# A change to a kernel

A Trainium2 kernel in raw Bass. Each change is traced through the code before it is run; then its result is given, and at the end why.

## The inputs

From the reference program:

~~~python
D_MODEL = 2048
BATCH = 1
SEQ = 256
DEPTH = 1
DEC_BATCH = 8
DEC_SEQ = 4
PAST_LEN = 1024
PAGE_SIZE = 128
A_HEADS = 8
A_DQK = 128
A_DV = 256
A_QK_W = A_HEADS * A_DQK
A_V_W = A_HEADS * A_DV
A_CHUNK = 64
GATE_CAP = 15.0
B_HEADS = 16
B_Q_LORA = 512
B_KV_LORA = 512
B_NOPE = 128
B_ROPE = 64
B_QK = B_NOPE + B_ROPE
B_V = 128
ROPE_THETA = 10000.0
Q_BLOCK = 128
ATTN_SCALE = B_QK ** -0.5
D_FF = 5632
CONV_W = 3
EPS = 1e-6
IN_SPLITS = (A_QK_W, A_QK_W, A_V_W, A_V_W, A_HEADS, A_HEADS, B_Q_LORA, B_KV_LORA, B_ROPE, D_MODEL, D_MODEL)
D_IN = sum(IN_SPLITS)
kernel_name = 'hybrid_mlstm_mla_convffn_step'
~~~

The reference program's inputs, by name, type and shape:

~~~text
x_prompt: float32 [1, 256, 2048]
x_sample: float32 [8, 4, 2048]
cache_kv_latent: float32 [1, 80, 128, 512]
cache_k_rope: float32 [1, 80, 128, 64]
state_mlstm_C: float32 [1, 8, 8, 128, 256]
state_mlstm_n: float32 [1, 8, 8, 128]
state_mlstm_m: float32 [1, 8, 8]
state_conv: float32 [1, 8, 2, 11264]
page_table: int32 [8, 8]
g_attn_norm: float32 [1, 2048]
w_in: float32 [1, 2048, 11344]
b_gates: float32 [1, 16]
g_q_a: float32 [1, 512]
w_uq: float32 [1, 512, 16, 192]
g_qk_nope_q: float32 [1, 128]
g_qk_rope_q: float32 [1, 32]
g_kv_a: float32 [1, 512]
w_uk: float32 [1, 512, 16, 128]
w_uv: float32 [1, 512, 16, 128]
g_qk_nope_k: float32 [1, 128]
g_qk_rope_k: float32 [1, 32]
g_mlstm_out: float32 [1, 2048]
w_branch_a: float32 [1, 2048, 2048]
w_branch_b: float32 [1, 2048, 2048]
w_out: float32 [1, 2048, 2048]
g_ffn_norm: float32 [1, 2048]
w_up: float32 [1, 2048, 11264]
w_conv: float32 [1, 3, 11264]
b_conv: float32 [1, 11264]
w_down: float32 [1, 5632, 2048]
~~~

## The kernel

This version passes the check below. Parts that the changes do not touch are left out, as marked.

~~~python
from contextlib import ExitStack
import math
import numpy as np
import concourse.bass as bass
from concourse import mybir
F32 = mybir.dt.float32
F32R = mybir.dt.float32r
I32 = mybir.dt.int32
ALU = mybir.AluOpType
ACT = mybir.ActivationFunctionType
AX = mybir.AxisListType
P = 128
D = 2048
KC = D // P
S_P, NB, S_S = 256, 8, 4
N_S = NB * S_S
T = S_P + N_S
TILES = [(0, 128), (128, 128), (256, 32)]
PAST, PAGE = 1024, 128
NPG = PAST // PAGE
NPOOL = 80
AH, DQK, DV = 8, 128, 256
BH, QL, KVL, NOPE, ROPE, BV = 16, 512, 512, 128, 64, 128
# ... lines 24 to 28 left out
FC = FF // P
# ... lines 30 to 36 left out
class At:
    def __init__(self, c, step=0, i=None):
        self.c, self.step, self.i = c, step, i
    def __add__(self, k):
        return At(self.c + k, self.step, self.i)
    def __sub__(self, k):
        return self + (-k)
    def of(self, mul=1, add=0):
        if self.i is None:
            return self.c * mul + add
        return self.i * (self.step * mul) + (self.c * mul + add)
    def div(self, n, add=0, mul=1):
        if self.i is None:
            return (self.c // n + add) * mul
        return self.i * (self.step // n * mul) + (self.c // n + add) * mul
    def mod(self, n):
        return self.c % n
def need(eng, sem, value):
    if isinstance(value, int) and value < 1:
        return
    eng.wait_ge(sem, value)
class Own:
    def __init__(self, sem):
        self.sem, self.count = sem, At(0)
# ... lines 61 to 70 left out
def constants():
# ... lines 72 to 107 left out
    half = ROPE // 2
# ... lines 109 to 124 left out
def build(nc, A, O):
    ctx = ExitStack()
    def sb(stack, name, shape, dt=F32):
        return stack.enter_context(nc.sbuf_tensor(name, shape, dt))
    def lasting(name):
        return ctx.enter_context(nc.semaphore(name))
    phase_sems = []
    def sem(name):
        phase_sems.append(nc.alloc_semaphore(name=name))
        return phase_sems[-1]
# ... lines 135 to 137 left out
        phase_sems.clear()
    table, where, table2, where2 = constants()
# ... lines 140 to 146 stand in the diff
    nm_dram = nc.dram_tensor("nm_scratch", (AH, T), F32, kind="Internal").ap()
    xnL_dram = nc.dram_tensor("xnL_scratch", (P, KC, T), F32, kind="Internal").ap()
    with ctx:
        bank = [ctx.enter_context(nc.psum_tensor(f"bank{i}", [P, 512], F32)) for i in range(8)]
        cst = sb(ctx, "cst", [P, table.shape[1]])
        vec = sb(ctx, "vec", [P, 60])
        gate_tok = sb(ctx, "gate_tok", [P, 3, 2 * AH])
        stage = sb(ctx, "stage", [P, 4, KC * P])
        XB, WB = 4 * KC * T, 8 * KC * P
        xnH = sb(ctx, "xnH", [P, KC, T], F32R)
        xnL = sb(ctx, "xnL", [P, KC, T], F32R)
# ... lines 158 to 160 left out
        def arena(name, shape, at, dt=F32):
            assert at + 4 * math.prod(shape[1:]) <= 2 * XB + 2 * WB
            return nc.alloc_sbuf_tensor_at(name, shape, dt, offset=ARENA + at)
# ... lines 164 to 171 left out
        n_all = sb(ctx, "n_all", [P, AH + NB * AH])
        def C(name, rows=None):
            o, r, n = where[name]
            return cst[0:(rows or r), o:o + n]
        ident = C("ident")
        ones = C("ones")
        eps = C("eps")
        G_ATTN, G_FFN, G_ML, G_QA, G_KVA, G_NQ, G_NK, G_RQ, G_RK = 0, 16, 32, 48, 52, 56, 57, 58, 59
# ... lines 180 to 182 left out
        def store(eng, dst, src, add=1):
# ... lines 184 to 194 left out
        w_landed = [lasting(f"w_landed{s}") for s in range(4)]
        w_hi = lasting("w_hi")
        w_lo = lasting("w_lo")
        w_done = lasting("w_done")
        z_free = [lasting(f"z_free{s}") for s in range(4)]
        def w_load(sp, n, view, col, width=P, k0=0, kc=KC):
# ... lines 201 to 204 left out
        def split_hi(act, n, width=P, kc=KC):
            need(act, w_landed[n.mod(4)], n.div(4, 1, 16))
            need(act, w_done, n.of(1, -1))
            a = stage[:, n.mod(4), :].rearrange("p (k m) -> p k m", m=P)[:, 0:kc, 0:width]
            h = ws["hi"][:, n.mod(2), :].rearrange("p (k m) -> p k m", m=P)[:, 0:kc, 0:width]
            act.activation(h, a, ACT.Copy).then_inc(w_hi, 1)
        def split_lo(dve, n, width=P, kc=KC):
            need(dve, w_hi, n.of(1, 1))
            a = stage[:, n.mod(4), :].rearrange("p (k m) -> p k m", m=P)[:, 0:kc, 0:width]
            h = ws["hi"][:, n.mod(2), :].rearrange("p (k m) -> p k m", m=P)[:, 0:kc, 0:width]
            lo = ws["lo"][:, n.mod(2), :].rearrange("p (k m) -> p k m", m=P)[:, 0:kc, 0:width]
            dve.tensor_tensor(lo, a, h.bitcast(F32), ALU.subtract).then_inc(w_lo, 1)
# ... lines 217 to 232 left out
        ws = {"hi": w_hi_t, "lo": w_lo_t}
# ... lines 234 to 275 left out
        def page_load(sp, b, j, slot, free=None):
# ... lines 277 to 294 left out
        class Norm:
# ... lines 296 to 340 left out
            def low(self, dve, c):
                dve.wait_ge(nm["hi"], self.h0 + c + 1)
                dve.tensor_tensor(self.L[:, c, :], self.buf["y"][:, c % 2, :], self.H[:, c, :].bitcast(F32), ALU.subtract).then_inc(nm["lo"], 1)
        Norm.calls = 0
        splits = [0]
        def norm(buf, src, nch, gain, psum, H=None, L=None):
# ... lines 347 to 356 left out
        with ExitStack() as heads:
            x_reg = sb(heads, "x_reg", [P, 3 * D])
            cp = sb(heads, "cp", [P, table2.shape[1]])
            rows = sb(heads, "gain_rows", [60, P])
            cqT = sb(heads, "cqT", [P, LC, T])
            zkr = sb(heads, "zkr", [W0, T])
# ... lines 363 to 369 stand in the diff
            rot = sb(heads, "rot", [P, 4, 3, h2])
            xT_reg = sb(heads, "xT_reg", [P, KC * T])
            assert DEAD + 4 * (16 * BLK + 8 * XKEY) <= nc.sbuf_base - 4 * HB * T
            ckvT = sb(heads, "ckvT", [P, LC, T])
            c_tok = sb(heads, "c_tok", [P, 3, KVL])
            vv = arena("vv", [P, 2, BH * BV], 0)
            KT = arena("KT", [P, BH, S_P], XB)
# ... lines 377 to 382 left out
            kr2 = arena("kr2", [P, T], 2 * XB + WB + 14464)
            rq = sb(heads, "rq", [P, 2, BH])
            mx = sb(heads, "mx_p", [P, 4, 2])
            sums = sb(heads, "sums_p", [P, 4, 2])
            t2_, s_sb = rb, rc[:, 0:S_P]
# ... lines 388 to 394 stand in the diff
            smp = xT_reg[:, 6 * T:6 * T + BH * N_S].rearrange("p (h s) -> p h s", h=BH)
            cqH, cqL = (nc.alloc_sbuf_tensor_at(x, [P, LC, T], F32R, offset=raw_at + i * 4 * LC * T)[:] for i, x in enumerate(("cqH", "cqL")))
            sqc = c_tok[:].rearrange("p t c -> p (t c)")[:, 0:LC * T].rearrange("p (k t) -> p k t", k=LC)
            uk2 = arena("uk2", [P, KVL], XB + BH * S_P * 4)
            uk3 = arena("uk3", [P, KVL], BH * S_P * 4)
# ... lines 400 to 412 left out
            kv_s = O["kv_latent_s"][0].rearrange("b s c -> (b s) c")
# ... lines 414 to 422 stand in the diff
            kg_t, kg_z, kg_ev, kg_m, kg_r, kg_d = (sem("kg_" + x) for x in ("t", "z", "ev", "m", "r", "d"))
# ... lines 424 to 426 left out
            s_ev, s_t, s_rt, s_rc, m_half, m_sum, m_rt, m_rc, m_q, m_sh, m_qr = (
                sem("s_" + x) for x in ("ev", "t", "rt", "rc", "mhalf", "msum", "mrt", "mrc", "mq", "msh", "mqr"))
            r_t, r_sq, r_sum, r_ss, ct_t, ct_ev = (
                sem("kr_" + x) for x in ("t", "sq", "sum", "ss", "ctt", "ctev"))
            k_mm, k_sq, k_smp, k_sum, k_add, k_rt, k_rc, k_new, k_nadd, k_nrt = (
                sem("k_" + x) for x in ("mm", "sq", "smp", "sum", "add", "rt", "rc", "new", "nadd", "nrt"))
# ... lines 433 to 435 left out
            e_s, e_sc, e_sm, e_mx, e_ex, e_rc, e_nm, e_t, e_tev, e_o, e_oev = (
                sem("e_" + x) for x in ("s", "sc", "sm", "mx", "ex", "rc", "nm", "t", "tev", "o", "oev"))
# ... lines 438 to 444 left out
            def uq_part(which, p):
                return ws[which][:, (p + 1) % 2, 0:LC * GW].rearrange("p (k m) -> p k m", k=LC)
            with nc.Block() as blk:
                @blk.sync
# ... lines 449 to 463 stand in the diff
                            return
                        need(sp, w_lo, n - 3)
                        slot = stage[:, 0, :].rearrange("p (k m) -> p k m", m=P)
                        sp.dma_start(slot[:, :, 0:ROPE], w_in_v[:, :, O_KR:O_KR + ROPE]).then_inc(w_landed[0], 16)
# ... lines 468 to 470 left out
                    sp.dma_start(cst[:, NID:], table_dram[:, NID:]).then_inc(cst_in, 16)
                    small(2)
                    small(3)
                    sp.dma_start(cp[:], table2_dram).then_inc(cp_in, 16)
                    sp.dma_start(page[:], A["page_table"].rearrange("b j -> (b j)").rearrange("(o n) -> o n", o=1)).then_inc(page_in, 16)
# ... lines 476 to 484 left out
                    def chunk(i):
# ... lines 486 to 490 left out
                                           (uv_v, (i - VCH) * 512, 512))
# ... lines 492 to 499 stand in the diff
                    sp.dma_start(xnL_dram, xnL[:].bitcast(F32)).then_inc(xL_out, 16)
                    chunk(6)
                    sp.wait_ge(x_H, KC)
                    sp.dma_start(xnH_dram, xnH[:].bitcast(F32)).then_inc(xH_out, 16)
# ... lines 504 to 531 left out
                            read(VCH + 3)
                            uk_again(1)
# ... lines 534 to 567 stand in the diff
                            mm = pe.matmul(bank[n][:, 0:T], ws["lo"][:, n, k * P:(k + 1) * P], xnH[:, k, :], start=False, stop=k == KC - 1)
                        mm.then_inc(w_done, 1)
                    def latent_sums(i, b):
                        for c in range(LC):
                            pe.wait_ge(z_free[c], i + 1)
                            mm = pe.matmul(b[:, 0:T], ones, sqc[:, c, :], start=c == 0, stop=c == LC - 1)
                        mm.then_inc(a_sum, 1)
                    pe.wait_ge(vec_in, 1)
# ... lines 576 to 582 stand in the diff
                        pe.wait_ge(uq_hi, p + 1)
                        pe.wait_ge(uq_lo, p + 1)
# ... lines 585 to 590 left out
                        for a in range(2):
                            h = 2 * p + a
                            if h < 4:
                                pe.wait_ge(z_free[(h + 1) % 4], 3 if h == 3 else 2)
                            else:
                                pe.wait_ge(q_sq, h - 3)
                            cols = slice(a * NOPE, (a + 1) * NOPE)
# ... lines 598 to 608 left out
                    def squares(p):
# ... lines 610 to 615 left out
                        for a in range(2):
                            h = 2 * p + a
                            g, j = h % 4, h // 4
                            at = slice(a * ROPE, (a + 1) * ROPE)
                            mm = pe.matmul(bank[7][g * N_S:(g + 1) * N_S, 0:S_P], onecol[at, 31 - j:63 - j], sqr[at, p % 2, 0:S_P], start=False, stop=j == 3)
# ... lines 621 to 627 stand in the diff
                    for p in range(PAIRS):
                        queries(p)
                        if p == 0:
                            latent_sums(1, bank[5])
                            pe.wait_ge(z_free[0], 3)
                            for t, (t0, n) in enumerate(TILES):
                                tr = pe.transpose(bank[6][0:n, t * W0:(t + 1) * W0], zkr[:, t0:t0 + n], ident[0:W0, 0:W0])
                            tr.then_inc(kg_t, 1)
# ... lines 636 to 648 left out
                    def flip(h):
# ... lines 650 to 654 left out
                        for k in range(LC):
                            tr = pe.transpose(bank[2 + h % 2][:, k * P:(k + 1) * P], w_[:, k, h % 4 * P:(h % 4 + 1) * P], ident)
# ... lines 657 to 666 left out
                    def absorbed(j):
                        pe.wait_ge(u_ab, j + 1)
                        need(pe, u_h, LC * j)
                        for k in range(LC):
                            tr = pe.transpose(bank[7][:, k * P:(k + 1) * P], ab[:, j % 2, k * P:(k + 1) * P], ident)
# ... lines 672 to 678 left out
                    def latent_rows(t):
                        need(pe, ct_ev, t)
                        t0, n = TILES[t]
                        for k in range(LC):
                            tr = pe.transpose(bank[7][0:n, k * P:(k + 1) * P], ckvT[:, k, t0:t0 + n], ident)
# ... lines 684 to 776 left out
                    def turn_p(h):
# ... lines 778 to 781 left out
                        for d in range(3):
                            tr = pe.transpose(bank[6][:, d * P:(d + 1) * P], sm[:, h % 4, d * P:(d + 1) * P], ident)
                        tr.then_inc(e_t, 1)
                    def values(h):
# ... lines 786 to 790 left out
                        cols = slice(h * BV, (h + 1) * BV)
# ... lines 792 to 812 left out
                        step(p)
# ... lines 814 to 845 stand in the diff
                        act.wait_ge(w_done, 8 + min(p, 1))
                        need(act, c_done, p - 1)
                        w_ = chunk_of(p, GW).rearrange("p k (a e) -> p k a e", a=2)
                        h_ = uq_part("hi", p)
# ... lines 850 to 853 left out
                    def root(i, b):
                        act.wait_ge(a_sum, i + 1)
                        need(act, a_n, LC * i)
                        act.activation(rc[:], b[:, 0:T], ACT.Sqrt, scale=1.0 / QL, bias=eps).then_inc(a_rt, 1)
# ... lines 858 to 879 left out
                    uq_high(0)
# ... lines 881 to 887 stand in the diff
                            act.wait_ge(q_mm, h + 1)
                            act.activation(qT[:, h, :], bank[(h + 1) % 4][:, 0:T], ACT.Copy, scale=gq[:, 0:1])
                            need(act, q_ind, p - 1)
                            need(act, q_smp, 3 * (p - 1))
                            act.activation(sqq[:, h % 4, :], bank[(h + 1) % 4][:, 0:T], ACT.Square).then_inc(q_sq, 1)
# ... lines 893 to 895 left out
                        act.activation(y[:, p % 2, :], bank[4 + p % 2][:, 0:T], ACT.Copy, scale=gq[:, 1:2]).then_inc(q_ra, 1)
                        act.activation(sqr[:, p % 2, :], bank[4 + p % 2][:, 0:T], ACT.Square).then_inc(q_rsq, 1)
# ... lines 898 to 917 left out
                    def key_root(i):
                        act.wait_ge(k_add, i + 1)
                        x_ = rkb[:, 2 * i:2 * i + 2, :]
# ... lines 921 to 975 left out
                    def exps(h):
                        act.wait_ge(e_mx, 2 * h + 2)
                        for t, (c0, c1) in enumerate(((0, P), (P, 3 * P))):
                            act.activation(sm[:, h % 4, c0:c1], sm[:, h % 4, c0:c1], ACT.Exp, bias=mx[:, h % 4, t:t + 1],
                                           accum_out=sums[:, h % 4, t:t + 1]).then_inc(e_ex, 1)
# ... lines 981 to 1013 left out
                        out(2 * p)
# ... lines 1015 to 1020 stand in the diff
                            pool.wait_ge(q_sq, h + 1)
# ... lines 1022 to 1028 left out
                    for m, g in enumerate((2, 0, 1)):
# ... lines 1030 to 1033 left out
                        pool.tensor_tensor(t1, b12, b11, ALU.subtract).then_inc(uk_diff, 1)
                        pool.tensor_tensor(t3, b22, b12, ALU.subtract).then_inc(uk_diff, 1)
                        pool.wait_ge(uk_diff, 4 * m + 1)
                        pool.tensor_tensor(t2, b22, t1, ALU.subtract).then_inc(uk_diff, 1)
                        pool.wait_ge(uk_diff, 4 * m + 3)
                        pool.tensor_tensor(t4, b21, t2, ALU.subtract).then_inc(uk_diff, 1)
                @blk.vector
                def _(dve):
                    dve.memset(rows[:], 0.0).then_inc(rows_zero, 1)
# ... lines 1043 to 1071 stand in the diff
                        dve.wait_ge(a_rc, i + 1)
                        for c in range(LC):
                            dve.scalar_tensor_tensor(dst[:, c, :], dst[:, c, :], vec[:, gain + c:gain + c + 1], rc[:], ALU.mult, ALU.mult).then_inc(a_n, 1)
                    def uq_low(p):
# ... lines 1076 to 1081 left out
                        dve.tensor_tensor(l_[:, :, 2 * NOPE:].rearrange("p k (a e) -> p k a e", a=2), w_[:, :, :, NOPE:],
                                          h_[:, :, 2 * NOPE:].rearrange("p k (a e) -> p k a e", a=2).bitcast(F32), ALU.subtract).then_inc(uq_lo, 1)
# ... lines 1084 to 1208 left out
        with ExitStack() as ph:
            NJ = NPG + 1
            HQ = BH * S_S
# ... lines 1212 to 1317 left out
            MT = spare[0:AH, 992:992 + 2 * T].rearrange("p (x t) -> p x t", x=2)
# ... lines 1319 to 1844 left out
                    def low(b, i, op):
                        if i >= PR:
                            b, i = b + 1, i - PR
                        pool.wait_ge(a_hi, b.of(7 * PR, 7 * i + op + 1))
                        need(pool, a_lo, b.of(7 * PR, 7 * i + op))
                        pool.tensor_tensor(lat[:, op, 1, :], latents(op), lat[:, op, 0, :].bitcast(F32), ALU.subtract).then_inc(a_lo, 1)
# ... lines 1851 to 2213 left out
        GATES = 8
# ... lines 2215 to 2223 left out
        with ExitStack() as ph:
# ... lines 2225 to 2244 left out
            n_tr = sb(ph, "n_tr", [AH + NB * AH, P])
# ... lines 2246 to 2267 left out
            with nc.Block() as blk:
# ... lines 2269 to 2295 left out
                def _(pe):
                    def step(h, j):
                        a = h.mod(2)
                        if j == 0:
                            read_out(pe, h, 2)
                            need(pe, H["csu"], h.of(NB))
                            for t in range(3):
                                tr = pe.transpose(bank[4][:, t * P:(t + 1) * P], kT_[:, a, t * P:(t + 1) * P], ident)
                            tr.then_inc(H["t"], 1)
                            for t in range(3):
                                tr = pe.transpose(bank[5][:, t * P:(t + 1) * P], vT_[:, 0, t * P:(t + 1) * P], ident)
                            tr.then_inc(H["t"], 1)
                        if j == 1:
                            pe.wait_ge(H["kw"], h.of(3, 3))
                            read_out(pe, h, 3)
                            for t in range(3):
                                tr = pe.transpose(bank[4][:, t * P:(t + 1) * P], vT_[:, 1, t * P:(t + 1) * P], ident)
# ... lines 2313 to 2342 left out
                        if j >= 4:
# ... lines 2344 to 2350 left out
                            for g in range(4):
                                at = slice(g * N_S, (g + 1) * N_S)
                                mm = pe.matmul(bank[4 + g][:, 0:DVE_], km[at, i, :], vt[at, 2, 0:DVE_], start=True, stop=True)
# ... lines 2354 to 2368 stand in the diff
                        a = h.mod(2)
                        z = bank[n.mod(4)][:, 0:T]
# ... lines 2371 to 2461 left out
                def _(dve):
                    def step(h, j):
# ... lines 2464 to 2518 left out
                        if j >= 4:
                            dve.wait_ge(H["cs"], h.of(2, j - 3))
                            for g in range(4):
                                b = 4 * (j - 4) + g
                                c_ = Cs[:, a, b, :]
                                dve.scalar_tensor_tensor(c_, c_, decb[:, b, col], bank[4 + g][:, 0:DVE_], ALU.mult, ALU.add).then_inc(H["csu"], 1)
                        if j == 5:
                            dve.wait_ge(H["csu"], h.of(NB, NB))
                            dve.tensor_copy(n_all[:, AH:].rearrange("p (b h) -> p b h", h=AH)[:, :, col].rearrange("p b o -> p (b o)"),
                                            Cs[:, a, :, DV:].rearrange("p b o -> p (b o)")).then_inc(H["ncp"], 1)
                    def heads_(h, n, blocks, chain):
                        for j in range(steps(h)):
# ... lines 2531 to 2536 stand in the diff
                    dve.memset(dn[:], 1.0).then_inc(H["one"], 1)
                    dve.memset(ssm[:], 1.0).then_inc(H["one"], 1)
                    dve.wait_ge(H["one"], 3)
# ... lines 2540 to 2547 stand in the diff
        N_U = N_O + KC
        def chunk(t, c):
            return t[:, bass.ds(c.of(), 1), :].rearrange("p o t -> p (o t)")
        def out_load(sp, c, m):
            w_load(sp, c + (N_O + m), wo_v, c.of(P, m * P))
# ... lines 2553 to 2575 left out
        with nc.Block() as blk:
            @blk.sync
            def _(sp):
# ... lines 2579 to 2590 left out
            def _(pe):
# ... lines 2592 to 2624 left out
                def high(q):
                    act.wait_ge(b_a, q.of(1, 1))
                    act.activation(chunk(haH, q), chunk(hT, q), ACT.Copy).then_inc(b_h, 1)
# ... lines 2628 to 2639 left out
            def _(dve):
# ... lines 2641 to 2657 left out
                def low(q):
                    dve.wait_ge(b_h, q.of(1, 1))
                    dve.tensor_tensor(chunk(haL, q), chunk(hT, q), chunk(haH, q).bitcast(F32), ALU.subtract).then_inc(b_l, 1)
# ... lines 2661 to 2677 left out
        CR = 2 * NB + CW + 1
        QF = 2 * FC // 8
# ... lines 2680 to 2683 left out
        cv = sb(ctx, "cv", [P, 2 * FC, CR + 2])
        axH = sb(ctx, "axH", [P, NX, T], F32R)
# ... lines 2686 to 2691 stand in the diff
        acc = sqs[:, 2, :]
        sg = sb(ctx, "sg_f", [P, 2, CE])
        a32 = sb(ctx, "a32", [P, 2, T])
        rb = sb(ctx, "rb_f", [P, T])
# ... lines 2696 to 2702 stand in the diff
        c_t, c_ev, c_out, y_t, y_ev, y_out, y_last, y_mid = (sem(x) for x in ("cv_t", "cv_ev", "cv_out", "y_t", "y_ev", "y_out", "y_last", "y_mid"))
        y_p = O["y_prompt"][0].rearrange("(t p) d -> p t d", p=P)
# ... lines 2705 to 2738 left out
        with nc.Block() as blk:
            @blk.sync
            def _(sp):
                def rows(q):
                    need(sp, r_t, q - 1)
                    cols = slice(q * QF * P, (q + 1) * QF * P)
                    sp.dma_start(rin[0:2 * NB, q % 2, :], A["state_conv"][0].rearrange("b r f -> (b r) f")[:, cols]).then_inc(rin_in[q % 2], 16)
                    sp.dma_start(rin[2 * NB:2 * NB + CW, q % 2, :], A["w_conv"][0][:, cols]).then_inc(rin_in[q % 2], 16)
                    sp.dma_start(rin[CR - 1:CR, q % 2, :], A["b_conv"][:, cols]).then_inc(rin_in[q % 2], 16)
                rows(0)
                rows(1)
                for c in range(KC):
# ... lines 2751 to 2753 left out
                        out_load(sp, At(c + 4), 0)
# ... lines 2755 to 2761 stand in the diff
                for g in range(2):
                    def up(j, beyond=False):
                        for m in range(4):
                            if j.i is None and j.c == GRP - 2:
# ... lines 2766 to 2776 left out
                for t, s in ((0, y_last), (1, y_mid), (2, y_last)):
                    n = TILES[t][1]
                    cols = slice((KC - 2) * P, KC * P)
# ... lines 2780 to 2785 left out
            def _(pe):
                def rows(q):
                    pe.wait_ge(rin_in[q % 2], 48 * (q // 2 + 1))
                    need(pe, r_ev, q - 3)
                    for k in range(QF):
                        tr = pe.transpose(bank[4 + q % 4][:, k * CR:(k + 1) * CR], rin[:, q % 2, k * P:(k + 1) * P], ident[0:CR, 0:CR])
# ... lines 2792 to 2798 left out
                def first_block(n):
# ... lines 2800 to 2802 left out
                    for k in range(KC):
                        pe.wait_ge(n_L, k + 1)
                        hi = ws["hi"][:, n.mod(2), k * P:(k + 1) * P]
# ... lines 2806 to 2877 left out
                def high(c):
                    n = At(N_O + c)
                    act.wait_ge(z_free[n.mod(4)], n.div(4, 1))
                    act.activation(xnH[:, c, :], hT[:, c, :], ACT.Copy, scale=vec[:, G_FFN + c:G_FFN + c + 1]).then_inc(n_H, 1)
                    need(act, n_acc, c - 1)
                    act.activation(sqs[:, c % 2, :], hT[:, c, :], ACT.Square).then_inc(n_sq, 1)
# ... lines 2884 to 2953 left out
            def _(pool):
# ... lines 2955 to 2964 left out
                for g in range(2):
                    def up(j, beyond=False):
                        for m in range(4):
                            n, u = up_at(g, j, m), up_count(g, j, m)
                            kind, a = m % 2, m // 2
# ... lines 2970 to 2988 left out
            def _(dve):
# ... lines 2990 to 2997 stand in the diff
                                             ALU.mult, ALU.subtract).then_inc(n_L, 1)
# ... lines 2999 to 3004 stand in the diff
                added(KC - 1)
                low(KC - 1)
                split_lo(dve, At(N_U + 1))
                dve.wait_ge(n_rt, 1)
                dve.reciprocal(rb[:], rb[:]).then_inc(n_r, 1)
                dve.wait_ge(u_zero, 1)
                dve.wait_ge(n_r, 1)
                for g in range(2):
                    def up(j, beyond=False):
                        for m in range(4):
                            n, u = up_at(g, j, m), up_count(g, j, m)
                            kind, a = m % 2, m // 2
# ... lines 3017 to 3081 left out
~~~

## The check

Each version is built for the chip and then run in the instruction-level simulator with its race detector on. The run must end, and the outputs must be finite and agree with the reference within bounds. A version can fail by a data race, a semaphore race, a deadlock, NaN or inf, wrong values, a read of memory that it has not written, or a refusal by the build. The simulator fills memory that was never written with NaN and refuses most reads of bytes that still belong to an earlier tile. The race detector takes semaphore waits and drains, with what follows from them, as order. Queue order serves between TensorE's matmuls and transposes, except in the row-tile case below; on another engine it does not order a compute instruction's write after an earlier compute instruction's read, whatever the distance. It also counts as data races, when nothing orders them, two engines on one PSUM bank and 32-partition quadrant, reads included; two matmuls from different row tiles of one tiling mode into one bank and quadrant; and two Pool instructions in which different Q7 cores both read or both write the same 16 partitions, the cores being counted from each operand's start partition. A wait on an engine's compute instruction covers its earlier compute instructions. Most reads of SBUF or PSUM bytes last written under another tensor's name are refused, padding included.

## Change 1, to the kernel above

~~~diff
--- before.py
+++ after.py
@@ -140,7 +140,8 @@
     NID = 2 * P + 1
     table_dram = nc.inline_tensor(table, "shape_tables").ap()
     table2_dram = nc.inline_tensor(table2, "turn_tables").ap()
-    xT_dram = nc.dram_tensor("xT_scratch", (P, KC, T), F32, kind="Internal").ap()
+    x_dram = nc.dram_tensor("x_scratch", (T, D), F32, kind="Internal").ap()
+    x_quads = x_dram.rearrange("(b i) d -> i b d", i=32)
     hb_dram = nc.dram_tensor("hb_scratch", (P, BH, S_P), F32, kind="Internal").ap()
     hbs_dram = nc.dram_tensor("hbs_scratch", (P, BH, N_S), F32, kind="Internal").ap()
     xnH_dram = nc.dram_tensor("xnH_scratch", (P, KC, T), F32, kind="Internal").ap()
@@ -363,7 +364,7 @@
             y = sb(heads, "y_x", [P, 2, T])
             rw = sb(heads, "rw", [P, 3 * P])
             rb = sb(heads, "rb", [P, T])
-            ssx = sb(heads, "ssx", [P, 3])
+            ssx = sb(heads, "ssx", [P, 6])
             rc = sb(heads, "rc", [P, T])
             gq = sb(heads, "gq", [P, 2])
             krg = sb(heads, "krg", [P, 3, W0])
@@ -388,7 +389,10 @@
             x_tok = x_reg[:].rearrange("p (t d) -> p t d", t=3)
             qT = x_reg[:, 0:BH * T].rearrange("p (h t) -> p h t", h=BH)
             sqq = x_reg[:, BH * T:BH * T + 4 * T].rearrange("p (s t) -> p s t", s=4)
-            xT = xT_reg[:].rearrange("p (k t) -> p k t", k=KC)
+            x_s2_t = arena("x_s2_t", [P, D], 2 * XB + WB + 4 * KC * P)
+            x_rows = [xT_reg[:, 0:D], xT_reg[:, D:2 * D], x_s2_t[0:N_S, :]]
+            junk = KT[:].rearrange("p h s -> p (h s)")[:, D:2 * D]
+            XG = D // 4
             qr = xT_reg[:, HB * T:].rearrange("p (h t) -> p h t", h=HB)
             sqk = xT_reg[:, 0:4 * T].rearrange("p (s t) -> p s t", s=4)
             sqr = xT_reg[:, 4 * T:6 * T].rearrange("p (s t) -> p s t", s=2)
@@ -414,9 +418,11 @@
             kr_s = O["k_rope_s"][0].rearrange("b s c -> (b s) c")
             gates_in, id_in, cp_in, rows_zero, rows_in, vec_t, vec_in = (sem(x) for x in ("gates_in", "id_in", "cp_in", "rows_zero", "rows_in", "vec_t", "vec_in"))
             x_in = [sem(f"x_in{t}") for t in range(3)]
-            x_t, x_cp, x_one, x_ss, x_rt, x_rc, x_rw, x_rb, x_re, x_y, x_H, x_L = (
-                sem("x_" + x) for x in ("t", "cp", "one", "ss", "rt", "rc", "rw", "rb", "re", "y", "H", "L"))
-            xT_out, xH_out, xL_out = sem("xT_out"), sem("xH_out"), sem("xL_out")
+            x_in1 = [sem(f"x_in1{h}") for h in range(2)]
+            x_t, x_one, x_ss, x_s2, x_b1, x_rt, x_rc, x_H, x_L, x_wh, x_s2m = (
+                sem("x_" + x) for x in ("t", "one", "ss", "s2", "b1", "rt", "rc", "H", "L", "wh", "s2m"))
+            x_sc0, x_sc1, x_sc1a, x_sc2 = (sem("x_sc" + x) for x in ("0", "1", "1a", "2"))
+            x_out, xH_out, xL_out = sem("x_out"), sem("xH_out"), sem("xL_out")
             c_land = [sem(f"c_land{s}") for s in range(4)]
             c_done = sem("c_done")
             a_sum, a_rt, a_rc, a_n = (sem("a_" + x) for x in ("sum", "rt", "rc", "n"))
@@ -449,15 +455,10 @@
                 def _(sp):
                     sp.dma_start(cst[:, 0:NID], table_dram[:, 0:NID]).then_inc(id_in, 16)
                     sp.dma_start(x_tok[0:N_S, 2, :], A["x_sample"].rearrange("b s d -> (b s) d")).then_inc(x_in[2], 16)
-                    for t in range(2):
-                        sp.dma_start(x_tok[:, t, :], A["x_prompt"][0, t * P:(t + 1) * P]).then_inc(x_in[t], 16)
-                    sp.wait_ge(rows_zero, 1)
-                    for name, r0, nr in (("g_attn_norm", G_ATTN, 16), ("g_ffn_norm", G_FFN, 16), ("g_mlstm_out", G_ML, 16),
-                                         ("g_q_a", G_QA, 4), ("g_kv_a", G_KVA, 4), ("g_qk_nope_q", G_NQ, 1), ("g_qk_nope_k", G_NK, 1)):
-                        sp.dma_start(rows[r0:r0 + nr, :], A[name][0].rearrange("(c p) -> c p", p=P)).then_inc(rows_in, 16)
-                    for name, r in (("g_qk_rope_q", G_RQ), ("g_qk_rope_k", G_RK)):
-                        for h in range(4):
-                            sp.dma_start(rows[r:r + 1, 32 * h:32 * h + 32], A[name]).then_inc(rows_in, 16)
+                    sp.dma_start(x_tok[:, 0, :], A["x_prompt"][0, 0:P]).then_inc(x_in[0], 16)
+                    for h in range(2):
+                        half = slice(h * D // 2, (h + 1) * D // 2)
+                        sp.dma_start(x_tok[:, 1, half], A["x_prompt"][0, P:2 * P, half]).then_inc(x_in1[h], 16)
                     def small(n):
                         if n < 8:
                             w_load(sp, At(n), w_in_v, (O_CQ if n < 4 else O_CKV) + n % 4 * P)
@@ -492,8 +493,10 @@
                         sp.dma_start(chunk_of(i, width), view[:, :, c0:c0 + width]).then_inc(c_land[slot_of(i)], 16)
                     chunk(0)
                     chunk(1)
-                    sp.wait_ge(x_cp, KC)
-                    sp.dma_start(xT_dram, xT).then_inc(xT_out, 16)
+                    for landed_ in (x_in[2], x_in[0], x_in1[0], x_in1[1]):
+                        sp.wait_ge(landed_, 16)
+                    sp.dma_start(x_dram[0:S_P].rearrange("(t p) d -> p t d", p=P), x_tok[:, 0:2, :]).then_inc(x_out, 16)
+                    sp.dma_start(x_dram[S_P:T], x_tok[0:N_S, 2, :]).then_inc(x_out, 16)
                     for i in range(2, 6):
                         chunk(i)
                     sp.wait_ge(x_L, KC)
@@ -534,34 +537,44 @@
                 @blk.tensor
                 def _(pe):
                     pe.wait_ge(id_in, 16)
-                    for t in (2, 0, 1):
-                        pe.wait_ge(x_in[t], 16)
-                    def turn_x(c):
-                        need(pe, x_cp, c - 2)
-                        for t, (t0, n) in enumerate(TILES):
-                            tr = pe.transpose(bank[4 + c % 3][:, t0:t0 + n], x_tok[0:n, t, c * P:(c + 1) * P], ident[0:n, 0:n])
-                        tr.then_inc(x_t, 1)
-                    for c in range(3):
-                        turn_x(c)
+                    for _ in range(8):
+                        pe.matmul(bank[2][:, 0:2 * P], ident, cst[:, 0:2 * P], start=True, stop=True)
                     pe.wait_ge(rows_in, 16 * 15)
                     pe.transpose(bank[3][:, 0:60], rows[:], ident[0:60, 0:60]).then_inc(vec_t, 1)
-                    pe.wait_ge(x_rw, 1)
-                    for t, (t0, n) in enumerate(TILES):
-                        mm = pe.matmul(bank[7][:, t0:t0 + n], rw[0:n, t * P:(t + 1) * P], ident[0:n, 0:n], start=True, stop=True)
-                    mm.then_inc(x_rb, 1)
-                    for c in range(3, KC):
-                        turn_x(c)
-                    def half(n, k):
+                    def turn_x(c, tiles):
+                        if c % 4 == 0:
+                            g = c // 4
+                            for t in tiles:
+                                if t == 1:
+                                    pe.wait_ge(x_sc1a if g % 2 else x_sc1, g // 2 + 1)
+                                else:
+                                    pe.wait_ge(x_sc2 if t else x_sc0, g + 1)
+                        for t in tiles:
+                            t0, n = TILES[t]
+                            tr = pe.transpose(bank[4 + c % 4][:, t0:t0 + n], x_rows[t][0:n, c * P:(c + 1) * P], ident[0:n, 0:n])
+                        if 1 in tiles:
+                            tr.then_inc(x_t, 1)
+                    for c in range(4):
+                        turn_x(c, (0, 2))
+                    for c in range(4):
+                        turn_x(c, (1,))
+                    def high_half(n, k):
                         out_ = bank[n][:, 0:T]
                         w_ = ws["hi"][:, n, k * P:(k + 1) * P]
                         pe.matmul(out_, w_, xnH[:, k, :], start=k == 0, stop=False)
                         pe.matmul(out_, w_, xnL[:, k, :], start=False, stop=False)
                     for k in range(KC):
+                        if k == 12:
+                            pe.wait_ge(w_hi, 1)
+                        elif k % 4 == 0:
+                            pe.wait_ge(x_wh, k // 4 + 1)
                         pe.wait_ge(x_L, k + 1)
-                        for n in range(2):
-                            if k == 0:
-                                pe.wait_ge(w_hi, n + 1)
-                            half(n, k)
+                        high_half(0, k)
+                        if k + 4 < KC:
+                            turn_x(k + 4, (0, 2, 1))
+                    pe.wait_ge(w_hi, 2)
+                    for k in range(KC):
+                        high_half(1, k)
                     for n in range(2):
                         pe.wait_ge(w_lo, n + 1)
                         for k in range(KC):
@@ -576,7 +589,6 @@
                     for n in range(2, 9):
                         block(pe, At(n), At(n), lambda k: xnH[:, k, :], lambda k: xnL[:, k, :], width=W0 if n == 8 else P)
                         if n == 4:
-                            pe.wait_ge(x_re, 1)
                             latent_sums(0, bank[7])
                     def queries(p):
                         w_, wl = uq_part("hi", p), uq_part("lo", p)
@@ -621,7 +633,6 @@
                         mm.then_inc(q_ind, 1)
                     def ra(p):
                         return y[:, p % 2, :]
-                    pe.wait_ge(x_cp, KC)
                     pe.wait_ge(cst_in, 16)
                     pe.wait_ge(cp_in, 16)
                     pe.wait_ge(cq_lo, 1)
@@ -814,32 +825,46 @@
                     values(BH - 1)
                 @blk.scalar
                 def _(act):
+                    act.wait_ge(x_one, 1)
+                    act.activation(rc[:, 0:1], ssx[:, 5:6], ACT.Sqrt)
+                    act.wait_ge(rows_zero, 1)
+                    for name, r0, nr in (("g_attn_norm", G_ATTN, 16), ("g_ffn_norm", G_FFN, 16), ("g_mlstm_out", G_ML, 16),
+                                         ("g_q_a", G_QA, 4), ("g_kv_a", G_KVA, 4), ("g_qk_nope_q", G_NQ, 1), ("g_qk_nope_k", G_NK, 1)):
+                        act.dma_start(rows[r0:r0 + nr, :], A[name][0].rearrange("(c p) -> c p", p=P)).then_inc(rows_in, 16)
+                    for name, r in (("g_qk_rope_q", G_RQ), ("g_qk_rope_k", G_RK)):
+                        for h in range(4):
+                            act.dma_start(rows[r:r + 1, 32 * h:32 * h + 32], A[name]).then_inc(rows_in, 16)
                     act.wait_ge(id_in, 16)
-                    act.wait_ge(x_one, 1)
-                    junk = KT[:].rearrange("p (t h) s -> p t (h s)", t=2)
-                    for i, t in enumerate((2, 0, 1)):
-                        n = TILES[t][1]
-                        act.wait_ge(x_in[t], 16)
-                        need(act, x_ss, i - 1)
-                        act.activation(junk[0:n, i % 2], x_tok[0:n, t, :], ACT.Square, accum_out=ssx[0:n, t:t + 1]).then_inc(x_ss, 1)
+                    act.wait_ge(x_in[0], 16)
+                    act.activation(junk, x_tok[:, 0, :], ACT.Square, accum_out=ssx[:, 0:1]).then_inc(x_ss, 1)
+                    act.wait_ge(x_ss, 1)
+                    act.activation(ssx[:, 0:1], ssx[:, 0:1], ACT.Sqrt, scale=1.0 / D, bias=eps).then_inc(x_rt, 1)
+                    act.wait_ge(x_in1[0], 16)
+                    act.activation(junk[:, 0:D // 2], x_tok[:, 1, 0:D // 2], ACT.Square, accum_out=ssx[:, 1:2]).then_inc(x_ss, 1)
+                    act.wait_ge(x_s2, 1)
+                    act.activation(ssx[0:N_S, 2:3], ssx[0:N_S, 2:3], ACT.Sqrt, scale=1.0 / D, bias=eps[0:N_S]).then_inc(x_rt, 1)
+                    act.wait_ge(x_in1[1], 16)
+                    act.activation(junk[:, D // 2:], x_tok[:, 1, D // 2:], ACT.Square, accum_out=ssx[:, 3:4]).then_inc(x_ss, 1)
                     act.wait_ge(x_ss, 3)
-                    act.activation(ssx[:], ssx[:], ACT.Sqrt, scale=1.0 / D, bias=eps).then_inc(x_rt, 1)
-                    def copied(c):
+                    act.wait_ge(x_b1, 1)
+                    act.activation(ssx[:, 3:4], ssx[:, 3:4], ACT.Sqrt, scale=1.0 / D, bias=ssx[:, 4:5]).then_inc(x_rt, 1)
+                    act.wait_ge(x_rc, 3)
+                    for g in (1, 3):
+                        act.activation(x_rows[1][:, g * XG:(g + 1) * XG], x_tok[:, 1, g * XG:(g + 1) * XG], ACT.Copy, scale=ssx[:, 3:4]).then_inc(x_sc1a, 1)
+                    def first_high(g):
+                        if g == 0:
+                            act.wait_ge(w_landed[0], 16)
+                        part = slice(g * 4 * P, (g + 1) * 4 * P)
+                        act.activation(ws["hi"][:, 0, part], stage[:, 0, part], ACT.Copy).then_inc(x_wh if g < 3 else w_hi, 1)
+                    act.wait_ge(vec_in, 1)
+                    def high(c):
                         act.wait_ge(x_t, c + 1)
-                        act.activation(xT[:, c, :], bank[4 + c % 3][:, 0:T], ACT.Copy).then_inc(x_cp, 1)
-                    def high(c):
-                        act.wait_ge(x_y, c + 1)
-                        act.activation(xnH[:, c, :], y[:, c % 2, :], ACT.Copy).then_inc(x_H, 1)
-                    for c in range(3):
-                        copied(c)
-                    act.wait_ge(x_rb, 1)
-                    act.activation(rb[:], bank[7][:, 0:T], ACT.Copy).then_inc(x_re, 1)
-                    split_hi(act, At(0))
+                        act.activation(xnH[:, c, :], bank[4 + c % 4][:, 0:T], ACT.Copy, scale=vec[:, G_ATTN + c:G_ATTN + c + 1]).then_inc(x_H, 1)
                     for c in range(KC):
-                        if c + 3 < KC:
-                            copied(c + 3)
                         high(c)
-                        if c == 1:
+                        if c in (0, 2, 4, 6):
+                            first_high(c // 2)
+                        if c == 11:
                             split_hi(act, At(1))
                     def uq_high(p):
                         landed(act, p)
@@ -881,7 +906,7 @@
                     small(8)
                     uq_high(1)
                     act.wait_ge(q_g, 2)
-                    act.wait_ge(xT_out, 16)
+                    act.wait_ge(x_out, 32)
                     def queries(p):
                         for a in range(2):
                             h = 2 * p + a
@@ -1015,6 +1040,9 @@
                     out(BH - 1)
                 @blk.gpsimd
                 def _(pool):
+                    pool.wait_ge(x_rc, 2)
+                    for g in range(4):
+                        pool.tensor_scalar(x_rows[2][:, g * XG:(g + 1) * XG], x_tok[0:N_S, 2, g * XG:(g + 1) * XG], ssx[0:N_S, 2:3], None, ALU.mult).then_inc(x_sc2, 1)
                     for p in range(PAIRS):
                         for a in range(2):
                             h = 2 * p + a
@@ -1043,29 +1071,41 @@
                     dve.memset(ssx[:], 1.0).then_inc(x_one, 1)
                     dve.memset(krg[:], 0.0).then_inc(kg_z, 1)
                     dve.memset(qLZ[:].rearrange("p b q -> p (b q)").bitcast(F32), 0.0).then_inc(qd_z, 1)
-                    dve.wait_ge(x_rt, 1)
-                    dve.reciprocal(ssx[:], ssx[:]).then_inc(x_rc, 1)
-                    dve.wait_ge(x_rc, 1)
-                    dve.tensor_copy(rw[:].rearrange("p (t m) -> p t m", t=3), ssx[:].unsqueeze(2).broadcast_to([P, 3, P])).then_inc(x_rw, 1)
+                    dve.wait_ge(x_in[2], 16)
+                    dve.tensor_tensor(x_rows[2], x_tok[0:N_S, 2, :], x_tok[0:N_S, 2, :], ALU.mult).then_inc(x_s2m, 1)
+                    dve.wait_ge(x_s2m, 1)
+                    dve.tensor_reduce(ssx[0:N_S, 2:3], x_rows[2], AX.X, ALU.add).then_inc(x_s2, 1)
+                    def rows_scaled(t, col, g, done):
+                        cols = slice(g * XG, (g + 1) * XG)
+                        dve.tensor_scalar(x_rows[t][:, cols], x_tok[:, t, cols], ssx[:, col:col + 1], None, ALU.mult).then_inc(done, 1)
                     dve.wait_ge(vec_t, 1)
                     dve.tensor_copy(vec[:], bank[3][:, 0:60]).then_inc(vec_in, 1)
-                    dve.wait_ge(vec_in, 1)
+                    dve.wait_ge(x_rt, 1)
+                    dve.reciprocal(ssx[:, 0:1], ssx[:, 0:1]).then_inc(x_rc, 1)
+                    dve.wait_ge(x_rc, 1)
+                    rows_scaled(0, 0, 0, x_sc0)
+                    dve.wait_ge(x_rt, 2)
+                    dve.reciprocal(ssx[0:N_S, 2:3], ssx[0:N_S, 2:3]).then_inc(x_rc, 1)
+                    dve.wait_ge(x_ss, 2)
+                    dve.wait_ge(id_in, 16)
+                    dve.scalar_tensor_tensor(ssx[:, 4:5], ssx[:, 1:2], 1.0 / D, eps, ALU.mult, ALU.add).then_inc(x_b1, 1)
+                    rows_scaled(0, 0, 1, x_sc0)
+                    dve.wait_ge(x_rt, 3)
+                    dve.reciprocal(ssx[:, 3:4], ssx[:, 3:4]).then_inc(x_rc, 1)
+                    dve.wait_ge(x_rc, 3)
+                    rows_scaled(1, 3, 0, x_sc1)
+                    rows_scaled(1, 3, 2, x_sc1)
+                    rows_scaled(0, 0, 2, x_sc0)
+                    rows_scaled(0, 0, 3, x_sc0)
+                    for c in range(KC):
+                        dve.wait_ge(x_H, c + 1)
+                        dve.scalar_tensor_tensor(xnL[:, c, :], bank[4 + c % 4][:, 0:T], vec[:, G_ATTN + c:G_ATTN + c + 1], xnH[:, c, :].bitcast(F32),
+                                                 ALU.mult, ALU.subtract).then_inc(x_L, 1)
+                    dve.wait_ge(x_wh, 3)
+                    split_lo(dve, At(0))
+                    split_lo(dve, At(1))
                     dve.scalar_tensor_tensor(gq[:, 0:1], vec[:, G_NQ:G_NQ + 1], SCALE, vec[:, G_NK:G_NK + 1], ALU.mult, ALU.mult).then_inc(q_g, 1)
                     dve.scalar_tensor_tensor(gq[:, 1:2], vec[:, G_RQ:G_RQ + 1], SCALE, vec[:, G_RK:G_RK + 1], ALU.mult, ALU.mult).then_inc(q_g, 1)
-                    dve.wait_ge(x_re, 1)
-                    def low(c):
-                        dve.wait_ge(x_H, c + 1)
-                        dve.tensor_tensor(xnL[:, c, :], y[:, c % 2, :], xnH[:, c, :].bitcast(F32), ALU.subtract).then_inc(x_L, 1)
-                    for c in range(KC):
-                        dve.wait_ge(x_cp, c + 1)
-                        need(dve, x_L, c - 1)
-                        dve.scalar_tensor_tensor(y[:, c % 2, :], xT[:, c, :], vec[:, G_ATTN + c:G_ATTN + c + 1], rb[:], ALU.mult, ALU.mult).then_inc(x_y, 1)
-                        if c >= 1:
-                            low(c - 1)
-                        if c == 12:
-                            split_lo(dve, At(0))
-                    low(KC - 1)
-                    split_lo(dve, At(1))
                     def latent(i, dst, gain):
                         dve.wait_ge(a_rt, i + 1)
                         dve.reciprocal(rc[:], rc[:]).then_inc(a_rc, 1)
@@ -2354,15 +2394,16 @@
                             mm.then_inc(H["cs"], 1)
                     def heads_(h, n, blocks, chain):
                         for j in range(steps(h)):
+                            if h.i is None and h.c == AH and j == GATES - 1:
+                                pe.wait_ge(H["ncp"], AH)
+                                pe.wait_ge(H["nall"], AH)
+                                pe.transpose(bank[4][0:AH + NB * AH, 0:P], n_all[:], ident).then_inc(H["t"], 1)
                             if blocks and not (h.i is None and h.c == 0 and j < 2):
                                 block(pe, n + j, n + j, lambda k: xnH[:, k, :], lambda k: xnL[:, k, :])
                             if chain and j < 6:
                                 step(h - 1, j)
                     pe.wait_ge(xn_back, 112)
                     head_pairs(pe, heads_)
-                    pe.wait_ge(H["ncp"], AH)
-                    pe.wait_ge(H["nall"], AH)
-                    pe.transpose(bank[4][0:AH + NB * AH, 0:P], n_all[:], ident).then_inc(H["t"], 1)
                 @blk.scalar
                 def _(act):
                     def evac(h, n, j):
@@ -2531,6 +2572,9 @@
                             if blocks:
                                 if not (h.i is None and h.c == 0 and j < 1):
                                     split_lo(dve, n + (j + 1))
+                            if h.i is None and h.c == AH and j == GATES - 2:
+                                dve.wait_ge(H["t"], 3 * AH + 1)
+                                dve.tensor_copy(n_tr[:], bank[4][0:AH + NB * AH, 0:P]).then_inc(H["fin"], 1)
                             if chain and j < 6:
                                 step(h - 1, j)
                     dve.memset(vt[:, :, DV:], 1.0).then_inc(H["one"], 1)
@@ -2540,8 +2584,6 @@
                     for a in range(2):
                         dve.memset(Cp[:, a, :], 0.0).then_inc(cp_out[a], 16)
                     head_pairs(dve, heads_)
-                    dve.wait_ge(H["t"], 3 * AH + 1)
-                    dve.tensor_copy(n_tr[:], bank[4][0:AH + NB * AH, 0:P]).then_inc(H["fin"], 1)
         recycle()
         N_B = N_A + 2 * KC
         N_O = N_B + 2 * KC
@@ -2686,6 +2728,7 @@
         axL = sb(ctx, "axL", [P, NX, T], F32R)
         rin = nc.alloc_sbuf_tensor_at("rin", [CR, 2, QF * P], F32, offset=nc.sbuf_base - 8 * NX * T)
         xb = sb(ctx, "xb", [P, 2, T])
+        xq = sb(ctx, "xq", [P, 2, T])
         e = sb(ctx, "e", [P, 2, 2, EXT])
         cc = sb(ctx, "cc", [P, 2, 2, EXT])
         sqs = nc.alloc_sbuf_tensor_at("sqs", [P, 3, T], F32, offset=nc.sbuf_base - 16 * EXT)
@@ -2696,7 +2739,7 @@
         cvo, yb, yl = out_rows[:, 0:18 * P].rearrange("p (r m) -> p r m", m=P), out_rows[:, 18 * P:24 * P], out_rows[:, 24 * P:30 * P]
         yb, yl = (b.rearrange("p (t m) -> p t m", t=3) for b in (yb, yl))
         rin_in, r_t, r_ev = [sem("rin_in0"), sem("rin_in1")], sem("r_t"), sem("r_ev")
-        xb_in = [sem("xb_in0"), sem("xb_in1")]
+        xb_in, xb_t = [sem("xb_in0"), sem("xb_in1")], sem("xb_t")
         n_H, n_L, n_sq, n_acc, n_sum, n_rt, n_r = (sem("fn_" + x) for x in ("H", "L", "sq", "acc", "sum", "rt", "r"))
         (u_zero, u_prev, u_new, u_id, u_cv, u_sg, u_g, u_a, u_H, u_L) = (
             sem("u_" + x) for x in ("zero", "prev", "new", "id", "cv", "sg", "g", "a", "H", "L"))
@@ -2755,7 +2798,9 @@
                     if c >= 2:
                         n = At(N_O + c - 2)
                         sp.wait_ge(z_free[n.mod(4)], n.div(4, 1))
-                    sp.dma_start(xb[:, c % 2, :], xT_dram[:, c, :]).then_inc(xb_in[c % 2], 16)
+                    for q in range(4):
+                        part = slice(c * P + 32 * q, c * P + 32 * q + 32)
+                        sp.dma_start(xq[32 * q:32 * q + 32, c % 2, :].rearrange("i (b j) -> i b j", j=32), x_quads[:, :, part]).then_inc(xb_in[c % 2], 16)
                     if c in (5, 8, 11):
                         rows(c // 3 * 2)
                         rows(c // 3 * 2 + 1)
@@ -2990,8 +3035,14 @@
                 def added(c):
                     n = At(N_O + c)
                     dve.wait_ge(w_done, n.of(1, 1))
-                    dve.wait_ge(xb_in[c % 2], 16 * (c // 2 + 1))
+                    dve.wait_ge(xb_t, c + 1)
                     dve.tensor_tensor(hT[:, c, :], bank[n.mod(4)][:, 0:T], xb[:, c % 2, :], ALU.add).then_inc(z_free[n.mod(4)], 1)
+                def residual(c):
+                    if c >= 2:
+                        n = At(N_O + c - 2)
+                        dve.wait_ge(z_free[n.mod(4)], n.div(4, 1))
+                    dve.wait_ge(xb_in[c % 2], 64 * (c // 2 + 1))
+                    dve.transpose(xb[:, c % 2, :], xq[:, c % 2, :]).then_inc(xb_t, 1)
                 def low(c):
                     dve.wait_ge(n_H, c + 1)
                     dve.scalar_tensor_tensor(xnL[:, c, :], hT[:, c, :], vec[:, G_FFN + c:G_FFN + c + 1], xnH[:, c, :].bitcast(F32),
@@ -2999,6 +3050,7 @@
                 for c in range(KC):
                     if c:
                         added(c - 1)
+                    residual(c)
                     split_lo(dve, At(N_O + c + 1))
                     if c:
                         low(c - 1)
~~~

### Trace

1. The diff, in order.
   - DRAM: `xT_dram` becomes `x_dram` (T, D) with view `x_quads`.
   - `ssx` grows to 6 columns. `x_s2_t` is new in the arena, `x_rows` lies over `xT_reg` and it, and `junk` is half of `KT`.
   - Semaphores: `x_in1`, `x_s2`, `x_b1`, `x_wh`, `x_s2m`, `x_sc*` and `x_out`.
   - SP: tile 1 loads in halves, gain rows move to the scalar queue, and the x store replaces the xT store.
   - PE: warm-up on bank 2, `turn_x` on banks 4-7, blocks 0 and 1 regrouped, waits on `x_re`, `x_cp`, `x_rb` gone.
   - ScalarE, Pool and DVE: row scaling before the transposes.
   - State phase: the `n_all` transpose and its copy move into the loop.
   - Last phase: `xq`, four DMAs per chunk, DVE transpose into `xb`, `xb_t`.

2. Where does `x_s2_t` lie? XB = 18432 and WB = 16384, so it covers 2·XB+WB+8192 to 2·XB+2·WB, which meets the arena assert with equality. By that layout it is slot 1 of `lo`. The next writer is `split_lo(dve, At(1))`. DVE has then waited `x_H` 16, ScalarE waited `x_t` 16, and PE had made its last read. The lo data is written afresh before PE reads it, so no stale name is read.

3. `junk` is floats 2048-4095 of KT, inside `xnL` (chunks 7 to 14). ScalarE writes it before any `x_H`, and DVE writes `xnL[:, c]` after `x_H` c+1. The second Square rewrites the first half after `x_ss` 1 was waited, and the third touches only the other half. Nothing reads junk.

4. Statistics.
   - Memset of `ssx` raises `x_one`. Column 2's reduce comes after a wait on `x_s2m`, a later DVE instruction, which also covers the memset.
   - Column 0: accumulated (`x_ss` 1), waited, square root (`x_rt` 1), reciprocal (`x_rc` 1).
   - Column 2: `x_s2`, `x_rt` 2, `x_rc` 2.
   - Column 4 is column 1 / D + eps after `x_ss` 2. Column 3's root is sqrt(col3/D + col4) after `x_ss` 3 and `x_b1`, then `x_rt` 3, `x_rc` 3. The value is the rms of both halves.
   - Column 5 feeds only the dummy Sqrt into `rc`, which is rewritten later.

5. Do waits circle at the start? DVE gives `rows_zero` and `x_one`, ScalarE issues 7 + 8 = 15 gain DMAs, PE waits 240, and DVE waits `vec_t`. Before that DVE needed only `x_in[2]`. ScalarE's `x_s2` comes before DVE's `vec_t` wait. No cycle.

6. Row scaling. `x_sc0` counts groups 0,1,2,3. `x_sc1` counts groups 0,2 and `x_sc1a` groups 1,3. PE at g = 0,1,2,3 asks `x_sc1` 1, `x_sc1a` 1, `x_sc1` 2, `x_sc1a` 2, which matches the group wanted. Pool writes `x_rows[2]` after `x_rc` 2, later than the DVE reduce that read the squares. All Pool operands start at partition 0 in SBUF, so the Q7 cores do not cross.

7. Banks 4-7. Chunk k+4 goes to bank 4+k%4 after `x_L` k+1. That increment follows both DVE's read and, through `x_H`, ScalarE's read. The two readers of one bank are ordered by `x_H`. The Trainium skill's PSUM page forbids two engines on one bank and quadrant, and this chain keeps them apart. `xnL` takes one PSUM and one SBUF input, which is legal.

8. Weight block 0: `first_high` runs after high(0), (2), (4), (6), giving `x_wh` 1, 2, 3 and then `w_hi` 1. PE asks for them at k = 0, 4, 8, 12. high(4) needs `turn_x(4)`, issued at k = 0, and high(6) needs the one from k = 2. `split_hi(At(1))` makes `w_hi` 2. No circular wait.

9. Removed waits. `x_re` guarded bank 7 and `x_cp` banks 4-6; PE now holds `x_L` 16, after every read of them. DVE's `vec_in` wait is gone, but its later wait on its own `x_rc` 1 covers the copy into `vec`. Bank 2's warm-up is followed by PE writes only, and bank 3 is guarded by PE's `vec_in` wait.

10. SP's `x_cp` wait also stood before `chunk(2)`. Could a chunk slot lie over `x_tok` or `xT_reg`? ScalarE writes `qT`, `sqq` and `sqr` there while `chunk_of(p)` is still being read, so such a slot would clash anyway. The slot lines are left out. `x_reg` is reused after `x_out` 32; the other readers of `x_tok` are covered through `x_t`.

11. State phase. At h = 8, j = 7 PE waits `ncp` 8 and writes bank 4. `ncp` for head 7 comes at DVE j = 5, after the four reads of banks 4-7 by `csu`. DVE waits for the transpose at j = 6, after `split_lo(n+7)`, and PE's block j = 6 needs only `split_lo(n+6)`, issued at j = 5. The count is 3·8+1 = 25. The lines of `steps` and `nall` are left out; head 7's `step` ends at j = 5.

12. Residual. `xq[32q+i, 32b+j]` = x[32b+i, 128c+32q+j]. The Trainium skill's VectorE page says the transpose works on independent 32×32 blocks, so `xb[32q+j, 32b+i]` holds x[32b+i, 128c+32q+j], the wanted x transposed; 288 = 9·32.

13. Its order. Four DMAs give 64 per use: c = 0 waits 64, c = 2 waits 128, c = 15 waits 512. The reload of `xq` slot c%2 waits `z_free` of chunk c-2, raised by `added(c-2)` after `residual(c-2)`. `xb` is rewritten under the same wait, and `added` waits `xb_t` c+1.

14. DVE now needs DMA c one iteration sooner. SP's load of N_O+c+4 needs the split of N_O+c, made at DVE iteration c-1, so it does not circle. SP's `rows` at c = 5, 8, 11 wait on `r_t`; PE's placement of them is left out. DVE has still split up to N_O+6 before chunk 6's data is demanded.

15. Space: `xq` adds 2304 bytes and `ssx` at most some padding; the total cannot be formed. A few more semaphores are allocated.

16. No fault follows from the printed lines. The riskiest new access is the Pool and DVE use of lo slot 1 as `x_s2_t`, closed by DVE's `x_H` 16 wait before `split_lo(dve, At(1))`. What remains is space and the hidden SP and PE order in the last phase. The forecast is a pass.

Verdict before the run: it passes the check (chance of passing: 80 in 100).

### Result

The version passed the check. It also gave the right result on a Trainium2 chip.

## Why change 1 passed

A near version failed with a data race:

~~~text
RaceCondition: Single-core race (core 0)
WRITE(xnL) without proper synchronization with prior op READ(KT_54) which is PE instruction #25, but this WRITE is only synchronized with PE instructions through #19.
Prior Instruction I-384 :  PE Matmult out=[dt.float32@bank4_set+256:[[512, 128], [1, 32]]] in=[dt.float32@cst_set:[[1579, 32], [1, 32]], dt.float32@KT_54_set+512:[[4096, 32], [1, 128]]] start_tensor_calc=True stop_tensor_calc=True is_transpose=True tile_size=(32, 128) tile_position=(0, 0) 
[cut]
~~~

From that version to this one:

~~~diff
--- before.py
+++ after.py
@@ -390,5 +390,6 @@
             qT = x_reg[:, 0:BH * T].rearrange("p (h t) -> p h t", h=BH)
             sqq = x_reg[:, BH * T:BH * T + 4 * T].rearrange("p (s t) -> p s t", s=4)
-            x_rows = [xT_reg[:, 0:D], xT_reg[:, D:2 * D], KT[:].rearrange("p h s -> p (h s)")[0:N_S, 0:D]]
+            x_s2_t = arena("x_s2_t", [P, D], 2 * XB + WB + 4 * KC * P)
+            x_rows = [xT_reg[:, 0:D], xT_reg[:, D:2 * D], x_s2_t[0:N_S, :]]
             junk = KT[:].rearrange("p h s -> p (h s)")[:, D:2 * D]
             XG = D // 4
~~~

The easiest place to break is where the third row tile, `x_rows[2]`, lives. PE still transposes it while DVE writes `xnL`: of DVE's `xnL` writes, `turn_x(k + 4, (0, 2, 1))` waits only `x_L` k+1.

The passing line puts it in `x_s2_t` at `2 * XB + WB + 4 * KC * P`, 8192 bytes that by the layout are slot 1 of the lo weights. Their next printed writer is `split_lo(dve, At(1))`, which follows DVE's wait for `x_H` 16, hence `x_t` 16 and the last transpose.

The near version used the first 2048 floats of `KT`, which lie over `xnL` chunks 0 to 7. The message names a PE read at `KT_54_set+512`, 128 wide: chunk 4 of tile 2. PE #25 is that read: 8 warm-ups, the gain transpose, 8 and 4 row transposes, two matmuls, then tile 0 and tile 2 of `turn_x(4)`. #19 is the transpose that raises `x_t` to 2. So the write is likely `xnL` chunk 1, floats 288 to 575, which meets 512 to 639 in 64 floats with only `x_H` 2 waited.

The deciding rule, from the message, is that a write needs a wait covering the earlier read on another engine. On a chip the write could land first and spoil the rows; that version was not run there.

The trace in hindsight. The forecast was right. Step 2 decided it: it placed `x_s2_t` in slot 1 of lo and closed it by `x_H` 16 and `x_t` 16 before `split_lo(dve, At(1))`. The near version differs only in where those rows lie, and it raced at the write of `xnL`. Step 16 named the same access as the riskiest. Step 1 is false in one detail: PE never waited on `x_rb`. It raised `x_rb` for ScalarE, and the PE wait that went with it was on `x_rw`. The forecast did not rest on this. Step 2 took the slot layout, step 10 the chunk slots, step 11 `steps` and `nall`, and step 14 the placing of `rows` on PE from left-out lines; step 15 could not form the space total. The pass settles those doubts for the simulator and the build: no chunk slot clashes, no wait circles, the space suffices. The chip run gave the right result as well.

To carry over. When scratch rows are laid over a buffer that a pipelined loop fills, compare byte ranges per iteration: the read made 4 chunks ahead must not fall in bytes that the writer reaches while holding only an earlier chunk's wait.
